# Layer norms, output stores and x1 transposes handled in quarters and halves, and the last head's value products placed inside an output-projection group

A Trainium2 kernel in raw Bass, reviewed for correctness before it was run.

## The reference

~~~python
import math, functools
import jax, jax.numpy as jnp
from jax import lax
import numpy as np
D_MODEL = 2048
BATCH = 1
SEQ = 256
DEPTH = 1
DEC_BATCH = 8
DEC_SEQ = 16
PAST_LEN = 128
CHUNK = 64
Q_BLOCK = 128
N_DIFF_HEADS = D_MODEL // 256
DIFF_QK_DIM = 64
DIFF_V_DIM = 2 * DIFF_QK_DIM
N_SB_HEADS = D_MODEL // 256
SB_HEAD_DIM = 128
DIFF_QK_COLS = N_DIFF_HEADS * 2 * DIFF_QK_DIM
DIFF_WIDTH = N_DIFF_HEADS * DIFF_V_DIM
SB_WIDTH = N_SB_HEADS * SB_HEAD_DIM
MIX_WIDTH = DIFF_WIDTH + SB_WIDTH
IN_SPLITS = (DIFF_QK_COLS, 2 * DIFF_QK_COLS, 2 * DIFF_QK_COLS + DIFF_WIDTH,
             2 * DIFF_QK_COLS + DIFF_WIDTH + SB_WIDTH,
             2 * DIFF_QK_COLS + DIFF_WIDTH + 2 * SB_WIDTH)
IN_COLS = 2 * DIFF_QK_COLS + DIFF_WIDTH + 3 * SB_WIDTH
PEER_HEADS = 8
PEER_N_KEYS = 128
PEER_EXPERTS = PEER_N_KEYS * PEER_N_KEYS
PEER_QUERY_DIM = 256
PEER_SUBKEY_DIM = PEER_QUERY_DIM // 2
PEER_TOPK = 16
PEER_TOKEN_BLOCK = 128
DEEPNORM_ALPHA = (2.0 * DEPTH) ** 0.25
DEEPNORM_BETA = (8.0 * DEPTH) ** -0.25
LN_EPS = 1e-5
SUBLN_EPS = 1e-5
kernel_name = "diff_stickbreak_peer_streaming_step"
def layer_norm(x, g, b):
    xf = x.astype(jnp.float32)
    mu = jnp.mean(xf, axis=-1, keepdims=True)
    var = jnp.mean(jnp.square(xf - mu), axis=-1, keepdims=True)
    return ((xf - mu) * lax.rsqrt(var + LN_EPS) * g + b).astype(x.dtype)
def alibi_slopes(n_heads):
    return jnp.exp2(-8.0 * (jnp.arange(n_heads, dtype=jnp.float32) + 1.0) / n_heads)
def diff_attention(q, q_pos, k, v, k_pos, lam, lam_init, subln_g):
    s = jnp.einsum('bqhcd,bkhcd->bhcqk', q.astype(jnp.float32), k.astype(jnp.float32)) * (DIFF_QK_DIM ** -0.5)
    dist = jnp.abs(q_pos[:, None] - k_pos[None, :]).astype(jnp.float32)
    bias = -alibi_slopes(N_DIFF_HEADS)[:, None, None, None] * dist
    mask = (k_pos[None, :] // CHUNK) <= (q_pos[:, None] // CHUNK)
    s = jnp.where(mask, s + bias, -jnp.inf)
    p = jax.nn.softmax(s, axis=-1)
    w = p[:, :, 0] - lam * p[:, :, 1]
    o = jnp.einsum('bhqk,bkhd->bqhd', w, v.astype(jnp.float32))
    o = o * lax.rsqrt(jnp.mean(o * o, axis=-1, keepdims=True) + SUBLN_EPS) * subln_g * (1.0 - lam_init)
    return o.astype(v.dtype)
def stick_breaking_attention(q, q_pos, k, v, k_pos):
    z = jnp.einsum('bqhd,bkhd->bhqk', q.astype(jnp.float32), k.astype(jnp.float32)) * (SB_HEAD_DIM ** -0.5)
    mask = k_pos[None, :] < q_pos[:, None]
    log_keep = jnp.where(mask, jax.nn.log_sigmoid(-z), 0.0)
    rev = lax.cumsum(log_keep, axis=3, reverse=True)
    later = jnp.concatenate([rev[..., 1:], jnp.zeros_like(rev[..., :1])], axis=-1)
    a = jnp.where(mask, jnp.exp(jax.nn.log_sigmoid(z) + later), 0.0)
    o = jnp.einsum('bhqk,bkhd->bqhd', a, v.astype(jnp.float32))
    return o.astype(v.dtype)
def sweep_query_blocks(fn, q, q_pos, k, v, k_pos):
    b, tq = q.shape[0], q.shape[1]
    if tq <= Q_BLOCK:
        return fn(q, q_pos, k, v, k_pos)
    nb = tq // Q_BLOCK
    qb = jnp.moveaxis(q.reshape((b, nb, Q_BLOCK) + q.shape[2:]), 1, 0)
    pb = q_pos.reshape(nb, Q_BLOCK)
    ob = lax.map(lambda a: fn(a[0], a[1], k, v, k_pos), (qb, pb))
    return jnp.moveaxis(ob, 0, 1).reshape((b, tq) + ob.shape[3:])
def peer_block(xb, w_q, subkeys, u_tab, v_tab):
    n = xb.shape[0]
    q = jnp.einsum('nd,de->ne', xb, w_q).reshape(n, PEER_HEADS, 2, PEER_SUBKEY_DIM)
    s = jnp.einsum('nhcd,hckd->nhck', q.astype(jnp.float32), subkeys.astype(jnp.float32))
    s1, i1 = lax.top_k(s[:, :, 0], PEER_TOPK)
    s2, i2 = lax.top_k(s[:, :, 1], PEER_TOPK)
    cand = (s1[..., :, None] + s2[..., None, :]).reshape(n, PEER_HEADS, PEER_TOPK * PEER_TOPK)
    cidx = (i1[..., :, None] * PEER_N_KEYS + i2[..., None, :]).reshape(n, PEER_HEADS, PEER_TOPK * PEER_TOPK)
    top, pos = lax.top_k(cand, PEER_TOPK)
    eidx = jnp.take_along_axis(cidx, pos, axis=-1)
    g = jax.nn.softmax(top, axis=-1)
    u = u_tab[eidx]
    act = jax.nn.gelu(jnp.einsum('nd,nhkd->nhk', xb, u).astype(jnp.float32), approximate=False) * g
    return jnp.einsum('nhk,nhkd->nd', act.astype(xb.dtype), v_tab[eidx])
def peer_ffn(x, w_q, subkeys, u_tab, v_tab):
    b, t, d = x.shape
    xf = x.reshape(b * t, d)
    n = xf.shape[0]
    pad = (-n) % PEER_TOKEN_BLOCK
    xp = jnp.pad(xf, ((0, pad), (0, 0))).reshape(-1, PEER_TOKEN_BLOCK, d)
    out = lax.map(lambda xb: peer_block(xb, w_q, subkeys, u_tab, v_tab), xp)
    return out.reshape(-1, d)[:n].reshape(b, t, d)
def trunk_layer(x, past, lam_init, w_in, w_out, lam_q1, lam_k1, lam_q2, lam_k2, subln_g,
                ln1_g, ln1_b, ln2_g, ln2_b, peer_w_q, peer_subkeys, peer_u, peer_v):
    b, t, _ = x.shape
    h = jnp.einsum('btd,de->bte', x, w_in)
    qd, kd, vd, qs, ks, vs = jnp.split(h, IN_SPLITS, axis=-1)
    qd = qd.reshape(b, t, N_DIFF_HEADS, 2, DIFF_QK_DIM)
    kd = kd.reshape(b, t, N_DIFF_HEADS, 2, DIFF_QK_DIM)
    vd = vd.reshape(b, t, N_DIFF_HEADS, DIFF_V_DIM)
    qs = qs.reshape(b, t, N_SB_HEADS, SB_HEAD_DIM)
    ks = ks.reshape(b, t, N_SB_HEADS, SB_HEAD_DIM)
    vs = vs.reshape(b, t, N_SB_HEADS, SB_HEAD_DIM)
    new_rows = (kd, vd, ks, vs)
    if past is None:
        past_len = 0
        kd_all, vd_all, ks_all, vs_all = new_rows
    else:
        past_len = past[0].shape[1]
        kd_all, vd_all, ks_all, vs_all = [jnp.concatenate([p, r], axis=1) for p, r in zip(past, new_rows)]
    q_pos = past_len + jnp.arange(t, dtype=jnp.int32)
    k_pos = jnp.arange(past_len + t, dtype=jnp.int32)
    lam = (jnp.exp(jnp.sum(lam_q1.astype(jnp.float32) * lam_k1.astype(jnp.float32)))
           - jnp.exp(jnp.sum(lam_q2.astype(jnp.float32) * lam_k2.astype(jnp.float32))) + lam_init)
    diff_fn = functools.partial(diff_attention, lam=lam, lam_init=lam_init, subln_g=subln_g)
    o_diff = sweep_query_blocks(diff_fn, qd, q_pos, kd_all, vd_all, k_pos)
    o_sb = sweep_query_blocks(stick_breaking_attention, qs, q_pos, ks_all, vs_all, k_pos)
    mixed = jnp.concatenate([o_diff.reshape(b, t, DIFF_WIDTH), o_sb.reshape(b, t, SB_WIDTH)], axis=-1)
    x = layer_norm(DEEPNORM_ALPHA * x + jnp.einsum('bte,ed->btd', mixed, w_out), ln1_g, ln1_b)
    x = layer_norm(DEEPNORM_ALPHA * x + peer_ffn(x, peer_w_q, peer_subkeys, peer_u, peer_v), ln2_g, ln2_b)
    return x, new_rows
def setup_inputs(seed: int = 0) -> dict:
    key = jax.random.key(seed)
    ks = jax.random.split(key, 32)
    f32 = jnp.float32
    def nrm(k, shape, scale):
        return jax.random.normal(k, shape, f32) * scale
    s_in = D_MODEL ** -0.5
    beta = DEEPNORM_BETA
    w_in = jnp.concatenate([
        nrm(ks[6], (DEPTH, D_MODEL, DIFF_QK_COLS), s_in),
        nrm(ks[7], (DEPTH, D_MODEL, DIFF_QK_COLS), s_in),
        nrm(ks[8], (DEPTH, D_MODEL, DIFF_WIDTH), s_in * beta),
        nrm(ks[9], (DEPTH, D_MODEL, SB_WIDTH), s_in),
        nrm(ks[10], (DEPTH, D_MODEL, SB_WIDTH), s_in),
        nrm(ks[11], (DEPTH, D_MODEL, SB_WIDTH), s_in * beta),
    ], axis=-1)
    return {
        "x_prompt": nrm(ks[0], (BATCH, SEQ, D_MODEL), 1.0),
        "x_sample": nrm(ks[1], (DEC_BATCH, DEC_SEQ, D_MODEL), 1.0),
        "cache_diff_k": nrm(ks[2], (DEPTH, DEC_BATCH, PAST_LEN, N_DIFF_HEADS, 2, DIFF_QK_DIM), 1.0),
        "cache_diff_v": nrm(ks[3], (DEPTH, DEC_BATCH, PAST_LEN, N_DIFF_HEADS, DIFF_V_DIM), beta),
        "cache_sb_k": nrm(ks[4], (DEPTH, DEC_BATCH, PAST_LEN, N_SB_HEADS, SB_HEAD_DIM), 1.0),
        "cache_sb_v": nrm(ks[5], (DEPTH, DEC_BATCH, PAST_LEN, N_SB_HEADS, SB_HEAD_DIM), beta),
        "w_in": w_in,
        "w_out": nrm(ks[12], (DEPTH, MIX_WIDTH, D_MODEL), MIX_WIDTH ** -0.5 * beta),
        "lam_q1": nrm(ks[13], (DEPTH, DIFF_QK_DIM), 0.1),
        "lam_k1": nrm(ks[14], (DEPTH, DIFF_QK_DIM), 0.1),
        "lam_q2": nrm(ks[15], (DEPTH, DIFF_QK_DIM), 0.1),
        "lam_k2": nrm(ks[16], (DEPTH, DIFF_QK_DIM), 0.1),
        "subln_g": 1.0 + nrm(ks[17], (DEPTH, DIFF_V_DIM), 0.02),
        "ln1_g": 1.0 + nrm(ks[18], (DEPTH, D_MODEL), 0.02),
        "ln1_b": nrm(ks[19], (DEPTH, D_MODEL), 0.02),
        "ln2_g": 1.0 + nrm(ks[20], (DEPTH, D_MODEL), 0.02),
        "ln2_b": nrm(ks[21], (DEPTH, D_MODEL), 0.02),
        "peer_w_q": nrm(ks[22], (DEPTH, D_MODEL, PEER_HEADS * PEER_QUERY_DIM), s_in),
        "peer_subkeys": nrm(ks[23], (DEPTH, PEER_HEADS, 2, PEER_N_KEYS, PEER_SUBKEY_DIM), PEER_SUBKEY_DIM ** -0.5),
        "peer_u": nrm(ks[24], (DEPTH, PEER_EXPERTS, D_MODEL), s_in * beta),
        "peer_v": nrm(ks[25], (DEPTH, PEER_EXPERTS, D_MODEL), beta),
    }
def reference(x_prompt, x_sample, cache_diff_k, cache_diff_v, cache_sb_k, cache_sb_v,
              w_in, w_out, lam_q1, lam_k1, lam_q2, lam_k2, subln_g,
              ln1_g, ln1_b, ln2_g, ln2_b, peer_w_q, peer_subkeys, peer_u, peer_v):
    y_prompt, y_sample = x_prompt, x_sample
    rows_p, rows_s = [], []
    for l in range(DEPTH):
        lam_init = 0.8 - 0.6 * math.exp(-0.3 * l)
        params = (w_in[l], w_out[l], lam_q1[l], lam_k1[l], lam_q2[l], lam_k2[l], subln_g[l],
                  ln1_g[l], ln1_b[l], ln2_g[l], ln2_b[l], peer_w_q[l], peer_subkeys[l], peer_u[l], peer_v[l])
        y_prompt, rp = trunk_layer(y_prompt, None, lam_init, *params)
        past = (cache_diff_k[l], cache_diff_v[l], cache_sb_k[l], cache_sb_v[l])
        y_sample, rs = trunk_layer(y_sample, past, lam_init, *params)
        rows_p.append(rp)
        rows_s.append(rs)
    new_diff_k_prompt = jnp.stack([r[0] for r in rows_p])
    new_diff_v_prompt = jnp.stack([r[1] for r in rows_p])
    new_sb_k_prompt = jnp.stack([r[2] for r in rows_p])
    new_sb_v_prompt = jnp.stack([r[3] for r in rows_p])
    new_diff_k_sample = jnp.stack([r[0] for r in rows_s])
    new_diff_v_sample = jnp.stack([r[1] for r in rows_s])
    new_sb_k_sample = jnp.stack([r[2] for r in rows_s])
    new_sb_v_sample = jnp.stack([r[3] for r in rows_s])
    return (y_prompt, y_sample, new_diff_k_prompt, new_diff_v_prompt, new_sb_k_prompt, new_sb_v_prompt,
            new_diff_k_sample, new_diff_v_sample, new_sb_k_sample, new_sb_v_sample)
_drawn_inputs = setup_inputs
def setup_inputs(seed=0):
    import zlib
    import numpy as np
    out = dict(_drawn_inputs(seed))
    spreads = {}
    factors = {'lam_k1': 3.155,
     'lam_k2': 2.995,
     'subln_g': 4.46,
     'ln2_g': 8.254,
     'ln2_b': 7.942,
     'cache_sb_k': 3.627}
    for name, (base, spread) in spreads.items():
        noise = np.random.default_rng([zlib.crc32(name.encode()), seed]).standard_normal(out[name].shape)
        drawn = base * np.exp(spread * noise) if base else spread * noise
        out[name] = __import__('jax').numpy.asarray(drawn.astype(out[name].dtype))
    for name, factor in factors.items():
        out[name] = (out[name] * factor).astype(out[name].dtype)
    return out
~~~

## The kernel before

This version passed the check below.

Parts that the change does not touch are left out, as marked.

~~~python
import math
from contextlib import ExitStack
from functools import partial
import concourse.bass as bass
from concourse import mybir
F32 = mybir.dt.float32
F32R = mybir.dt.float32r
I32 = mybir.dt.int32
U32 = mybir.dt.uint32
ALU = mybir.AluOpType
ACT = mybir.ActivationFunctionType
AX_X = mybir.AxisListType.X
P = 128
D = 2048
DT = D // P
NB = 3
T = NB * P
H = 8
STREAMS, FRAMES = 8, 16
CHUNK = 64
DIFF_SCALE = 64 ** -0.5
SB_SCALE = 128 ** -0.5
LAM_INIT = 0.8 - 0.6 * math.exp(0.0)
ALPHA = 2.0 ** 0.25
EPS = 1e-5
KEYS = 128
K = 16
EXPERTS = KEYS * KEYS
HIDDEN = 1e30
LOW = -3e38
ROW = 2048
UNIT = ROW // 2
UNITS = 12
HIGH_UNITS = 4
X_PARTS = 4
U_SLOTS = V_SLOTS = 4
DIAGS = V_SLOTS
HEADS = NB * H
GROUPS = ((0,), (1, 2))
OUT_ORDER = ((0, 0), (1, 0), (2, 0), (0, 1), (1, 1), (2, 1), (0, 2), (0, 3), (1, 2), (1, 3), (2, 2), (2, 3),
             (3, 0), (3, 1), (3, 2), (3, 3))
LANES = 4
def build(nc, x_t, x_rows, w_heads, kd_cache, ks_cache, vd_cache, vs_cache, w_out, lam_vecs, subln,
          ln1, ln2, w_q, subkeys, peer_u, peer_v, y_out, kd_out, ks_out, v_out):
    ctx = ExitStack()
    with ctx:
        def sb(name, shape, dt=F32):
            return ctx.enter_context(nc.sbuf_tensor(name, shape, dt))
        def sem(name):
            return ctx.enter_context(nc.semaphore(name))
        with ExitStack() as rounded:
            arena_r, x1_r, ln_rows_r = (
                rounded.enter_context(nc.sbuf_tensor(name, shape, F32R))
# ... lines 54 to 156 left out
        bank = [ctx.enter_context(nc.psum_tensor(f"bank{i}", [P, 512], F32)) for i in range(8)]
# ... lines 158 to 183 left out
        def sems(name):
            return [sem(f"{name}_block0"), sem(f"{name}_blocks12")]
        wo_loaded = [sem(f"wo_loaded{i}") for i in range(4)]
        wq_loaded = [sem(f"wq_loaded{i}") for i in range(4)]
        pair_loaded = [sem(f"pair_loaded{i}") for i in range(2)]
        wo_used, out_projected, residual_ready, stats_ready = map(
            sems, ("wo_used", "out_projected", "residual_ready", "stats_ready"))
        ln1_step, ln1_sd, ln1_scaled, ln1_done = map(sems, ("ln1_step", "ln1_sd", "ln1_scaled", "ln1_done"))
        x1_transposed, x1T_copied = sems("x1_transposed"), sems("x1T_copied")
        query_done = sems("query_done")
        query_copied, key_scored, key_copied = (
            [[sem(f"{name}_group{g}_head{i}") for i in range(2)] for g in range(2)]
            for name in ("query_copied", "key_scored", "key_copied"))
        half_read, topk_step, over_ready, expo_ready, gates_ready = map(
            sems, ("half_read", "topk_step", "over_ready", "expo_ready", "gates_ready"))
        idx_copied = sem("idx_copied")
        u_loaded = [sem(f"u_loaded{i}") for i in range(U_SLOTS)]
        v_loaded = [sem(f"v_loaded{i}") for i in range(V_SLOTS)]
        u_dotted, gelu_ready, coef_ready, diag_ready, v_added = (
            sem("u_dotted"), sem("gelu_ready"), sem("coef_ready"), sem("diag_ready"), sem("v_added"))
        ln2_stats = sem("ln2_stats")
        ln2_step, ln2_weighted, ln2_sd, ln2_scaled, y_ready, y_stored = (
            sem("ln2_step"), sem("ln2_weighted"), sem("ln2_sd"), sem("ln2_scaled"), sem("y_ready"), sem("y_stored"))
        block = ctx.enter_context(nc.Block())
        LEAD = 1
        POOL_CONSTS = 35
        waits_passed = {"dve": sem("dve_waits_passed"), "pool": sem("pool_waits_passed")}
        def wait_apart(eng, who, signal, value):
            eng.wait_ge(signal, value)
            eng.sem_inc(waits_passed[who], 1)
        @block.sync
        def _(sp):
            def load_qk(h, first=0):
                for s in range(first, 4):
                    if not isinstance(h, int) or h > 0:
                        sp.wait_ge(qk_projected, (h - 1) * 4 + s + 1)
                    sp.dma_start(w_slot[s], w_heads[h, :, s * ROW:(s + 1) * ROW]).then_inc(w_loaded[s], 16)
            def load_v(h):
                if not isinstance(h, int) or h > 0:
                    sp.wait_ge(v_projected, (h - 1) * NB + NB)
                sp.dma_start(flat[:, 10 * ROW:12 * ROW], w_heads[h, :, 4 * ROW:6 * ROW]).then_inc(w_loaded[4], 16)
            def load_past(h, part):
# ... lines 226 to 257 left out
            sp.wait_ge(v_projected, NB * H)
            sp.dma_start(x1[:, :, :], x_rows).then_inc(rows_loaded, 16)
            for i in range(2):
                sp.dma_start(wq_slot[i], w_q[i]).then_inc(wq_loaded[i], 16)
            for i in range(4, len(OUT_ORDER)):
                if i == 8:
                    sp.dma_start(ln_rows[:, :, :], ln1).then_inc(ln_loaded, 16)
                load_out(i)
            sp.wait_ge(values_done, H)
# ... lines 267 to 270 left out
                sp.dma_start(wq_slot[i], w_q[i]).then_inc(wq_loaded[i], 16)
            with sp.Fori(1, 4) as j:
                for i in range(4):
                    sp.wait_ge(query_done[0], (j - 1) * 4 + i + 1)
                    sp.dma_start(wq_slot[i], w_q[j * 4 + i]).then_inc(wq_loaded[i], 16)
            for i in range(2):
                sp.wait_ge(query_done[0], 3 * 4 + i + 1)
                sp.dma_start(w_pair[i], w_out[i]).then_inc(pair_loaded[i], 16)
            with sp.Fori(1, 8) as n:
                for i in range(2):
                    sp.wait_ge(wo_used[1], (n - 1) * 2 + i + 1)
                    sp.dma_start(w_pair[i], w_out[n * 2 + i]).then_inc(pair_loaded[i], 16)
            for i in range(2):
                sp.wait_ge(wo_used[1], 14 + i + 1)
                sp.dma_start(w_pair[i], w_q[i]).then_inc(pair_loaded[i], 16)
            sp.wait_ge(ln1_done[1], 2)
            sp.dma_start(ln_rows[:, :, :], ln2).then_inc(ln_loaded, 16)
            with sp.Fori(1, 8) as n:
                for i in range(2):
                    sp.wait_ge(query_done[1], (n - 1) * 2 + i + 1)
                    sp.dma_start(w_pair[i], w_q[n * 2 + i]).then_inc(pair_loaded[i], 16)
            for b in range(NB):
                sp.wait_ge(y_ready, b + 1)
                sp.dma_start(y_out[b], normed).then_inc(y_stored, 16)
            sp.wait_ge(y_stored, 16 * NB)
        @block.gpsimd
        def _(pool):
            n = [0]
            def const(ins):
                n[0] += 1
                ins.then_inc(pool_init, 1)
                pool.wait_ge(pool_init, n[0])
            def hide(tile, fill, pattern, base, mult, op=ALU.is_ge):
                const(pool.affine_select(out=tile, in_=tile, pattern=pattern, compare_op=op, fill=fill,
                                         base=base, channel_multiplier=mult))
            def only_own_stream(tile, fill):
                t = tile.rearrange("p (b j) -> p b j", b=STREAMS)
                hide(t, fill, [[-FRAMES, STREAMS], [0, FRAMES]], 0, 1)
                hide(t, fill, [[FRAMES, STREAMS], [0, FRAMES]], FRAMES - 1, -1)
            const(pool.memset(qd_half[0][64:P, :], 0.0))
# ... lines 311 to 327 left out
            hide(dist[:, 1, :], 0.0, [[1, 256]], -P, -1)
            const(pool.tensor_tensor(dist[:, 1, :], dist[:, 1, :], ramp[:, :], ALU.add))
            const(pool.tensor_copy(dist[:, 0, P:256], dist[:, 1, P:256]))
            only_own_stream(dist[:, 0, P:256], HIDDEN)
# ... lines 332 to 402 left out
        def _(act):
# ... lines 404 to 436 left out
            def attend(h, ahead):
# ... lines 438 to 442 left out
                for b in range(NB):
                    act.wait_ge(min_ready, h * NB + b + 1)
                    lo = P if b == 1 else 0
                    for c in range(2):
                        act.activation(probs[:, b, c, lo:256], probs[:, b, c, lo:256], ACT.Exp,
                                       bias=row_min[:, b, c:c + 1], scale=-1.0,
                                       accum_out=row_sum[:, b, c:c + 1]).then_inc(probs_ready, 1)
                if ahead:
# ... lines 451 to 453 left out
                act.wait_ge(soft_ready, h * 2 + 1)
                act.activation(soft, soft, ACT.Ln, bias=1.0).then_inc(soft_ready, 1)
                if ahead:
                    round_w(h + 1, 6)
# ... lines 458 to 472 left out
                act.wait_ge(values_done, h + 1)
                for kind in range(2):
                    act.activation(mixedT[0][:, h + kind * H, :], oT_ps[kind][:, 0:P], ACT.Copy)\
                       .then_inc(oT_copied, 1)
                    act.activation(mixedT[1][:, h + kind * H, :], oT_ps[kind][:, P:T], ACT.Copy)\
                       .then_inc(oT_copied, 1)
                if ahead:
# ... lines 480 to 496 left out
            act.wait_ge(oT_copied, 4 * H + LEAD)
            for j in range(6):
                act.activation(squares[:, j * 512:(j + 1) * 512], mixed_diff[j], ACT.Square).then_inc(squared, 1)
            for j in range(6):
                act.wait_ge(meaned, j + 1)
                act.activation(squares[:, j * 512:(j + 1) * 512], bank[j % 5][:, :], ACT.Sqrt,
                               bias=eps[:, :]).then_inc(rms_ready, 1)
            def ln1_deviation(grp):
                b0, b1 = GROUPS[grp][0], GROUPS[grp][-1] + 1
                act.wait_ge(ln1_step[grp], 1)
                act.activation(stdev[:, b0:b1], moments[:, b0:b1, 1], ACT.Sqrt, bias=eps[:, :])\
                   .then_inc(ln1_sd[grp], 1)
            def ln1_scale(grp):
                act.wait_ge(ln1_step[grp], 3)
                for b in GROUPS[grp]:
                    act.activation(x1[:, b, :], x1[:, b, :], ACT.Identity, scale=rstd[:, b:b + 1],
                                   bias=shift[:, b:b + 1]).then_inc(ln1_scaled[grp], 1)
            def copy_x1T(grp):
                for i in range(len(GROUPS[grp])):
                    for j in range(4):
                        act.wait_ge(x1_transposed[grp], i * 4 + j + 1)
                        act.activation(x1T[grp][:, 4 * j:4 * j + 4, i * P:(i + 1) * P],
                                       bank[4 + j][:, :].rearrange("p (t n) -> p t n", t=4),
                                       ACT.Copy).then_inc(x1T_copied[grp], 1)
            def copy_query(grp, j, i):
                n = len(GROUPS[grp]) * P
                act.wait_ge(query_done[grp], j * 4 + 2 * i + 2)
                act.activation(queryT[:, i, 0:2 * n], bank[4 + i][:, 0:2 * n], ACT.Copy)\
                   .then_inc(query_copied[grp][i], 1)
            def copy_keys(grp, j, i):
                nb = len(GROUPS[grp])
                act.wait_ge(key_scored[grp][i], j + 1)
# ... lines 529 to 554 left out
            def spread(g, quarter):
                if quarter == 0:
                    act.wait_ge(coef_ready, g + 1)
                for k in range(4 * quarter, 4 * quarter + 4):
                    act.wait_ge(v_added, g * K + k + 1)
                    act.activation(diag[:, k % DIAGS, :], ident[:, :], ACT.Copy, scale=coef[:, g, k:k + 1])\
                       .then_inc(diag_ready, 1)
            def spread_all(g):
                for quarter in range(4):
                    spread(g, quarter)
            def ln2_scale(b):
                act.wait_ge(ln2_step, b * 3 + 1)
                act.activation(stdev[:, b:b + 1], moments[:, b, 1:2], ACT.Sqrt, bias=eps[:, :]).then_inc(ln2_sd, 1)
                act.wait_ge(ln2_step, b * 3 + 3)
                if b > 0:
                    act.wait_ge(y_stored, 16 * b)
                for j in range(4):
                    act.activation(normed[:, j * 512:(j + 1) * 512], bank[4 * (b % 2) + j][:, :], ACT.Identity,
                                   scale=rstd[:, b:b + 1], bias=shift[:, b:b + 1]).then_inc(ln2_scaled, 1)
            activate(0)
            spread(0, 0)
            for i in range(2):
                copy_keys(0, 3, i)
            for quarter in range(1, 4):
                spread(0, quarter)
            for g in range(2):
                if g:
                    spread_all(g)
                gate_numerators(0, g + 2)
                activate(g + 1)
            spread_all(2)
# ... lines 586 to 623 left out
        def _(pe):
# ... lines 625 to 696 left out
            def turn(h):
# ... lines 698 to 703 left out
                mm.then_inc(transposed, 1)
            def values(h, kind):
                if kind == 0:
                    pe.wait_ge(wT_copied, h * 3 + 3)
                    pe.wait_ge(v_evacuated, h * NB + NB)
                pe.wait_ge(past_loaded[2 + kind], h * 16 + 16)
                past = (vd_past, vs_past)[kind]
                o = oT_ps[kind]
                d = slice(kind * P, (kind + 1) * P)
                past0, own0, own1, past2, own2 = ((0, 1, 2, 3, 4), (6, 7, 5, 8, 9))[kind]
                pe.matmul(o[:, 0:P], v_new[:, 0, d], weightsT[:, own0, :], start=True, stop=False,
                          skip_group_check=True)
                for j in range(STREAMS):
                    own = slice(j * FRAMES, (j + 1) * FRAMES)
                    pe.matmul(o[:, own], past[:, j, :], weightsT[:, past0, own], start=False,
                              stop=(j == STREAMS - 1), skip_group_check=True)
# ... lines 720 to 723 left out
                mm = pe.matmul(o[:, 2 * P:T], v_new[:, 2, d], weightsT[:, own2, :], start=False, stop=True,
                               skip_group_check=True)
                if kind == 1:
                    mm.then_inc(values_done, 1)
            for s in range(4):
# ... lines 729 to 732 left out
            with pe.Fori(0, H - 1) as h:
                own_scores(h)
                project_qk(h + 1, 0, {2 * j: partial(stream_scores, h, j) for j in range(STREAMS)})
                project_qk(h + 1, 1, {1: partial(past_scores, h)})
                project_qk(h + 1, 2)
                project_qk(h + 1, 3)
                turn(h)
                project_v(h + 1, 0)
                values(h, 0)
                project_v(h + 1, 1)
                values(h, 1)
                project_v(h + 1, 2)
            def project_out(grp, g, slot, banks, between={}):
                for i, out in enumerate(banks):
                    for e in range(4):
                        mm = pe.matmul(out[:, :], mixedT[grp][:, ((g + 2) % 4) * 4 + e, i * P:(i + 1) * P],
                                       slot[:, e * 512:(e + 1) * 512], start=(g == 0 and e == 0),
                                       stop=(g == 3 and e == 3))
                        for step in between.get(e, ()):
                            step()
                        if e == 3 and g == 3 and i + 1 < len(banks):
                            mm.then_inc(out_projected[grp], 1)
                mm.then_inc(wo_used[grp], 1)
            def turn_x1(grp):
                for i, b in enumerate(GROUPS[grp]):
                    pe.wait_ge(ln1_done[grp], i + 1)
                    for j in range(4):
                        if i:
                            pe.wait_ge(x1T_copied[grp], j + 1)
                        for t in range(4):
                            mm = pe.transpose(bank[4 + j][:, t * P:(t + 1) * P],
                                              x1[:, b, (4 * j + t) * P:(4 * j + t + 1) * P], ident[:, :])
                        mm.then_inc(x1_transposed[grp], 1)
            def project_query(grp, j, i, c, slot):
                n = len(GROUPS[grp]) * P
                if c == 0:
                    pe.wait_ge(query_copied[grp][i], j + LEAD)
                for t in range(DT):
                    mm = pe.matmul(bank[4 + i][:, c * n:(c + 1) * n], slot[:, t * P:(t + 1) * P], x1T[grp][:, t, :],
                                   start=(t == 0), stop=(t == DT - 1))
                mm.then_inc(query_done[grp], 1)
            def score_keys(grp, j, i):
                nb = len(GROUPS[grp])
# ... lines 776 to 782 left out
                mm.then_inc(key_scored[grp][i], 1)
            def project_block0(i, between={}):
                chunk, g = OUT_ORDER[i]
                pe.wait_ge(wo_loaded[i % 4], (i // 4) * 16 + 16)
                project_out(0, g, w_slot[i % 4], [bank[5 + chunk % 3]], between)
            def mean_of_squares(j):
                pe.wait_ge(squared, j + 1)
                if j == 5:
                    pe.wait_ge(rms_ready, 1)
                pe.matmul(bank[j % 5][:, :], mean_mat[:, :], squares[:, j * 512:(j + 1) * 512], start=True,
                          stop=True).then_inc(meaned, 1)
            own_scores(H - 1)
            pe.wait_ge(v_evacuated, NB * H)
            streams = [partial(stream_scores, H - 1, j) for j in range(STREAMS)]
            project_block0(0, {0: streams[0:3], 1: streams[3:6], 2: streams[6:8]})
            past_scores(H - 1)
            project_block0(1)
            project_block0(2)
            turn(H - 1)
            for kind in range(2):
                values(H - 1, kind)
            pe.wait_ge(oT_copied, 4 * H + LEAD)
            project_block0(3)
            for j in range(2):
                mean_of_squares(j)
            project_block0(4)
            project_block0(5)
            for j in range(2, 6):
                mean_of_squares(j)
            pe.wait_ge(diff_normed, 2)
            for i in range(6, len(OUT_ORDER)):
                if i == 12:
                    pe.wait_ge(residual_ready[0], 1)
                project_block0(i)
            pe.wait_ge(rms_ready, 6)
            turn_x1(0)
# ... lines 819 to 827 left out
            def start_block(b):
                for j in range(4):
                    pe.matmul(bank[4 * (b % 2) + j][:, :], ident_alpha[:, :], x1[:, b, j * 512:(j + 1) * 512],
                              start=True, stop=False, skip_group_check=True)
            def add_rows(g, quarter, half):
                for k in range(4 * quarter, 4 * quarter + 4):
                    pe.wait_ge(diag_ready, g * K + k + 1)
                    pe.wait_ge(v_loaded[k % V_SLOTS], (g * (K // V_SLOTS) + k // V_SLOTS) * 16 + 16)
                    for j in range(4):
                        mm = pe.matmul(bank[4 * half + j][:, :], diag[:, k % DIAGS, :],
                                       v_row[k % V_SLOTS][:, j * 512:(j + 1) * 512], start=False, stop=True,
                                       skip_group_check=True)
# ... lines 840 to 871 left out
            with pe.Fori(H, 2 * H) as g:
                for quarter in range(4):
                    add_rows(g, quarter, 1)
            pe.wait_ge(ln2_scaled, 4)
            start_block(2)
            with pe.Fori(2 * H, HEADS) as g:
# ... lines 878 to 880 left out
        def _(dve):
# ... lines 882 to 899 left out
            for i in range(2):
                dve.tensor_tensor_reduce(lam_prod[:, i, :], lam_in[:, 2 * i, :], lam_in[:, 2 * i + 1, :], 1.0, 0.0,
                                         ALU.mult, ALU.add, lam_dot[:, i:i + 1]).then_inc(dve_init, 1)
            dve.wait_ge(pool_init, POOL_CONSTS)
            dve.tensor_scalar(frame_i[:, :], frame_i[:, :], FRAMES - 1, None, ALU.bitwise_and).then_inc(dve_init, 1)
            dve.wait_ge(dve_init, 3)
            dve.tensor_copy(frame_f[:, :], frame_i[:, :]).then_inc(dve_init, 1)
            dve.tensor_scalar(gain8[:, :], gain[:, :], 1.0 - LAM_INIT, None, ALU.mult).then_inc(dve_init, 1)
            dve.wait_ge(dve_init, 5)
            dve.tensor_scalar(dist[:, 0, 0:P], dist[:, 0, 0:P], frame_f[:, 0:1], None, ALU.add).then_inc(dve_init, 1)
            dve.wait_ge(act_init, 1)
            dve.tensor_tensor(lam_diff[:, :], lam_exp[:, 1:2], lam_exp[:, 0:1], ALU.subtract).then_inc(dve_init, 1)
            dve.wait_ge(dve_init, 7)
            dve.tensor_scalar(neg_lam[:, :], lam_diff[:, :], -LAM_INIT, None, ALU.add).then_inc(dve_init, 1)
            dve.wait_ge(dve_init, 8)
            def attend(h, ahead):
# ... lines 916 to 919 left out
                for b in range(NB):
                    lo = P if b == 1 else 0
                    d = dist[:, min(b, 1):min(b, 1) + 1, lo:256].to_broadcast([P, 2, 256 - lo])
                    dve.scalar_tensor_tensor(
                        out=probs[:, b, :, lo:256], in0=d, scalar=slopes[:, bass.ds(h, 1)],
                        in1=diff_ps[b].rearrange("p (c n) -> p c n", c=2), op0=ALU.mult,
                        op1=ALU.subtract).then_inc(scores_read, 1)
                dve.scalar_tensor_tensor(out=logit[:, 0:512], in0=stick02_ps, scalar=SB_SCALE,
                                         in1=stick_mask[:, 0:512], op0=ALU.mult, op1=ALU.add).then_inc(scores_read, 1)
                dve.scalar_tensor_tensor(out=logit[:, 512:640], in0=stick1_ps, scalar=SB_SCALE,
                                         in1=stick_mask[:, 512:640], op0=ALU.mult, op1=ALU.add)\
                   .then_inc(scores_read, 1)
                for b in range(NB):
# ... lines 933 to 935 left out
                dve.wait_ge(scores_read, h * 5 + 5)
                dve.scalar_tensor_tensor(out=soft, in0=logit, scalar=-1.0, in1=logit, op0=ALU.mult,
                                         op1=ALU.min).then_inc(neg_abs_ready, 1)
                dve.wait_ge(probs_ready, h * 6 + 6)
                dve.reciprocal(row_inv[:, :, :], row_sum[:, :, :]).then_inc(inv_ready, 1)
                dve.wait_ge(inv_ready, h * 2 + 1)
                dve.tensor_scalar(lam_inv[:, :, :], row_inv[:, :, 1:2], neg_lam[:, 0:1], None, ALU.mult)\
                   .then_inc(inv_ready, 1)
                dve.wait_ge(transposed, h + LEAD)
                for b in range(NB):
                    lo = P if b == 1 else 0
                    w = weights[:, (0, 2, 3)[b]:(2, 3, 5)[b], :].rearrange("p s n -> p (s n)")
                    dve.tensor_scalar(w, probs[:, b, 0, lo:256], row_inv[:, b, 0:1], None, ALU.mult)\
                       .then_inc(half_weights, 1)
                dve.wait_ge(inv_ready, h * 2 + 2)
                for b in range(NB):
# ... lines 952 to 954 left out
                    dve.scalar_tensor_tensor(out=w, in0=probs[:, b, 1, lo:256], scalar=lam_inv[:, b, 0:1], in1=w,
                                             op0=ALU.mult, op1=ALU.add).then_inc(weights_ready, 1)
                dve.wait_ge(soft_ready, h * 2 + 2)
                dve.scalar_tensor_tensor(out=soft, in0=logit, scalar=0.0, in1=soft, op0=ALU.max, op1=ALU.add)\
                   .then_inc(softplus_ready, 1)
                dve.wait_ge(softplus_ready, h + 1)
                dve.wait_ge(sticks_ready, h + LEAD)
                for lo, hi in ((0, 256), (256, 512), (512, 640)):
                    back = slice(hi - 1, lo - 1 if lo else None, -1)
                    dve.tensor_tensor_scan(suffix[:, back], soft[:, back], zeros[:, 0:hi - lo], 0.0, ALU.add,
                                           ALU.add).then_inc(suffix_ready, 1)
                dve.wait_ge(suffix_ready, h * 3 + 3)
                dve.tensor_tensor(suffix, logit, suffix, ALU.subtract).then_inc(exponent_ready, 1)
                if ahead:
                    for u in range(6, UNITS):
                        low_w(h + 1, u)
            with dve.Fori(0, H - 1) as h:
                attend(h, True)
            attend(H - 1, False)
            for j in range(6):
                cols = slice(j * 512, (j + 1) * 512)
                dve.wait_ge(rms_ready, j + 1)
                dve.reciprocal(squares[:, cols], squares[:, cols]).then_inc(rms_inv, 1)
                dve.wait_ge(rms_inv, j + 1)
                dve.scalar_tensor_tensor(out=mixed_diff[j], in0=mixed_diff[j], scalar=gain8[:, 0:1],
                                         in1=squares[:, cols], op0=ALU.mult, op1=ALU.mult).then_inc(diff_normed, 1)
            def x1_chunk(b, n):
                return x1[:, b, :].rearrange("p (n c) -> p n c", n=4)[:, n, :]
            def add_residual(grp, n, banks, groups):
                nb = len(banks)
                for i, out in enumerate(banks):
                    b = GROUPS[grp][i]
                    if i + 1 < nb:
                        dve.wait_ge(out_projected[grp], n * (nb - 1) + i + 1)
                    else:
                        dve.wait_ge(wo_used[grp], groups)
                    dve.scalar_tensor_tensor(out=x1_chunk(b, n), in0=x1_chunk(b, n), scalar=ALPHA, in1=out[:, :],
                                             op0=ALU.mult, op1=ALU.add).then_inc(residual_ready[grp], 1)
                for i in range(nb):
                    b = GROUPS[grp][i]
                    dve.wait_ge(residual_ready[grp], n * nb + i + 1)
                    dve.bn_stats(stats[:, b, n, :], x1_chunk(b, n)).then_inc(stats_ready[grp], 1)
            def ln1_moments(grp):
                dve.wait_ge(stats_ready[grp], 4 * len(GROUPS[grp]))
                for b in GROUPS[grp]:
                    ins = dve.bn_aggr(moments[:, b, :], stats[:, b, :, :].rearrange("p n s -> p (n s)"))
                ins.then_inc(ln1_step[grp], 1)
            def ln1_shift(grp):
                b0, b1 = GROUPS[grp][0], GROUPS[grp][-1] + 1
                dve.wait_ge(ln1_sd[grp], 1)
                dve.reciprocal(rstd[:, b0:b1], stdev[:, b0:b1]).then_inc(ln1_step[grp], 1)
                dve.wait_ge(ln1_step[grp], 2)
                dve.scalar_tensor_tensor(out=shift[:, b0:b1], in0=moments[:, b0:b1, 0], scalar=-1.0,
                                         in1=rstd[:, b0:b1], op0=ALU.mult, op1=ALU.mult).then_inc(ln1_step[grp], 1)
            def ln1_affine(grp, i):
                b = GROUPS[grp][i]
                dve.wait_ge(ln_loaded, 16)
                dve.wait_ge(ln1_scaled[grp], i + 1)
                dve.tensor_tensor(x1[:, b, :], x1[:, b, :], ln_rows[:, 0, :], ALU.mult).then_inc(ln1_step[grp], 1)
                dve.wait_ge(ln1_step[grp], 4 + i)
                dve.tensor_tensor(x1[:, b, :], x1[:, b, :], ln_rows[:, 1, :], ALU.add).then_inc(ln1_done[grp], 1)
            dve.wait_ge(rows_loaded, 16)
            for n in range(4):
                add_residual(0, n, [bank[5 + n % 3]], OUT_ORDER.index((n, 3)) + 1)
            ln1_moments(0)
            ln1_shift(0)
            ln1_affine(0, 0)
            STEPS = {0: 45, 1: 75}
            def choose(grp, j, rows=None):
                nb = len(GROUPS[grp])
                nl = 2 * nb
                PER = STEPS[grp]
                n = [0]
                def ahead(ins):
                    n[0] += 1
                    ins.then_inc(topk_step[grp], 1)
# ... lines 1031 to 1058 left out
                ahead(dve.tensor_tensor(
                    cand, half_top[:, 0, 0:nl, :].rearrange("p l (i o) -> p l i o", o=1).to_broadcast(wide),
                    half_top[:, 1, 0:nl, :].rearrange("p l (o j) -> p l o j", o=1).to_broadcast(wide), ALU.add))
                settle()
                dve.wait_ge(half_read[grp], j + 1 + LEAD)
# ... lines 1064 to 1099 left out
                for c in range(2):
                    ahead(dve.tensor_reduce(picked[:, c, 0:nl, :], sums[:, c, 0:nl], AX_X, ALU.add))
                settle()
                ahead(dve.scalar_tensor_tensor(out=expert_f[:, 0:nl, :], in0=picked[:, 0, 0:nl, :],
                                               scalar=float(KEYS), in1=picked[:, 1, 0:nl, :], op0=ALU.mult,
                                               op1=ALU.add))
                if rows:
                    rows(every=True)
                dve.wait_ge(expo_ready[grp], j + 1)
                ahead(dve.tensor_reduce(expo_sum[:, 0:nl], expo[:, 0:nl, :], AX_X, ALU.add))
                settle()
                def place(tile):
                    if grp == 0:
                        return tile[:, 0:H, :].rearrange("p (h b) k -> p h b k", b=1)[:, bass.ds(j * 2, 2), :, :]
                    return tile[:, H:HEADS, :].rearrange("p (b h) k -> p h b k", b=nb)[:, bass.ds(j * 2, 2), :, :]
                def split(tile):
                    return tile.rearrange("p (h b) k -> p h b k", b=nb)
                ahead(dve.tensor_copy(place(expert), split(expert_f[:, 0:nl, :])))
                ahead(dve.reciprocal(expo_inv[:, 0:nl], expo_sum[:, 0:nl]))
                settle()
                ahead(dve.tensor_tensor(expo_out[:, 0:nl, :], expo[:, 0:nl, :],
                                        expo_inv[:, 0:nl].rearrange("p (l o) -> p l o", o=1)
                                        .to_broadcast([P, nl, K]), ALU.mult))
                settle()
                assert n[0] == PER, n[0]
                dve.tensor_copy(place(gate), split(expo_out[:, 0:nl, :])).then_inc(gates_ready[grp], 1)
            choose(0, 0)
            def dot(b, g, k):
                slot = k % U_SLOTS
                dve.wait_ge(u_loaded[slot], (g * (K // U_SLOTS) + k // U_SLOTS) * 16 + 16)
                dve.tensor_tensor_reduce(u_row[slot], u_row[slot], x1[:, b, :], 1.0, 0.0, ALU.mult, ALU.add,
                                         dots[:, k:k + 1]).then_inc(u_dotted, 1)
            def dots_of(b, g, k0=0, k1=K):
# ... lines 1133 to 1136 left out
            def weigh(g):
                dve.wait_ge(gelu_ready, g + 1)
                dve.tensor_tensor(coef[:, g, :], gelu[:, :], gate[:, g, :], ALU.mult).then_inc(coef_ready, 1)
            def dots_and_choice(b, g, grp, j):
                at = [0]
# ... lines 1142 to 1147 left out
                dve.wait_ge(gates_ready[grp], j + 1)
                weigh(g)
            def ln2(b):
                half = b % 2
                dve.wait_ge(v_added, (b + 1) * H * K + V_SLOTS)
                for j in range(4):
                    dve.bn_stats(stats[:, b, j, :], bank[4 * half + j][:, :]).then_inc(ln2_stats, 1)
                dve.wait_ge(ln2_stats, 4 * (b + 1))
                dve.bn_aggr(moments[:, b, :], stats[:, b, :, :].rearrange("p n s -> p (n s)")).then_inc(ln2_step, 1)
                dve.wait_ge(ln2_sd, b + 1)
                dve.reciprocal(rstd[:, b:b + 1], stdev[:, b:b + 1]).then_inc(ln2_step, 1)
                dve.wait_ge(ln2_step, b * 3 + 2)
                dve.scalar_tensor_tensor(out=shift[:, b:b + 1], in0=moments[:, b, 0:1], scalar=-1.0,
                                         in1=rstd[:, b:b + 1], op0=ALU.mult, op1=ALU.mult).then_inc(ln2_step, 1)
                dve.wait_ge(ln_loaded, 32)
                dve.wait_ge(ln2_scaled, 4 * (b + 1))
                dve.tensor_tensor(normed, normed, ln_rows[:, 0, :], ALU.mult).then_inc(ln2_weighted, 1)
                dve.wait_ge(ln2_weighted, b + 1)
                dve.tensor_tensor(normed, normed, ln_rows[:, 1, :], ALU.add).then_inc(y_ready, 1)
            def dots_choice_residual(g):
                dots_and_choice(0, g, 0, g + 1)
                add_residual(1, g, [bank[4], bank[5]], g * 4 + 4)
            dots_choice_residual(0)
            with dve.Fori(1, 3) as g:
                dots_choice_residual(g)
            dots_of(0, 3)
            weigh(3)
            add_residual(1, 3, [bank[4], bank[5]], 4 * 4)
            ln1_moments(1)
            dots_of(0, 4, 0, 4)
            ln1_shift(1)
            dots_of(0, 4, 4, 8)
            ln1_affine(1, 0)
            dots_of(0, 4, 8, 12)
# ... lines 1182 to 1201 left out
def kernel(x_prompt, x_sample, cache_diff_k, cache_diff_v, cache_sb_k, cache_sb_v, w_in, w_out, lam_q1, lam_k1,
# ... lines 1203 to 1208 left out
    w = a(w_in)[0]
    cols = lambda k: w[:, k * 1024:(k + 1) * 1024].reshape(DT, P, H, P).transpose(2, 1, 0, 3)
    qd, kd, vd, qs, ks, vs = (cols(k) for k in range(6))
    w_heads = np.concatenate([z.reshape(H, P, ROW) for z in (qd, kd, qs, ks)]
                             + [np.concatenate([vd, vs], axis=3).reshape(H, P, 2 * ROW)], axis=2)
# ... lines 1214 to 1235 left out
    for name, z in ins.items():
        arrays[name] = np.ascontiguousarray(z)
        args.append(nc.dram_tensor(name, z.shape, F32, kind="ExternalInput").ap())
    for name, shape in outs.items():
        args.append(nc.dram_tensor(name, shape, F32, kind="ExternalOutput").ap())
# ... lines 1241 to 1251 left out
~~~

## The change

The change shortens the serial stretches around the two layer norms. ScalarE and VectorE hand LN1 and LN2 rows over in 512-column quarters, TensorE transposes each LN1 quarter as soon as it is final, and the result is stored in two 1024-column halves. On TensorE the last head's transposes move ahead of the third output-projection group. The last head's value products are issued between that group's matmuls, so the projection covers the wait for the copied weights.

~~~diff
--- before.py
+++ after.py
@@ -206,8 +206,10 @@
             sem("ln2_step"), sem("ln2_weighted"), sem("ln2_sd"), sem("ln2_scaled"), sem("y_ready"), sem("y_stored"))
         block = ctx.enter_context(nc.Block())
         LEAD = 1
         POOL_CONSTS = 35
+        def x1_chunk(b, n):
+            return x1[:, b, :].rearrange("p (n c) -> p n c", n=4)[:, n, :]
         waits_passed = {"dve": sem("dve_waits_passed"), "pool": sem("pool_waits_passed")}
         def wait_apart(eng, who, signal, value):
             eng.wait_ge(signal, value)
             eng.sem_inc(waits_passed[who], 1)
@@ -282,18 +284,20 @@
                     sp.dma_start(w_pair[i], w_out[n * 2 + i]).then_inc(pair_loaded[i], 16)
             for i in range(2):
                 sp.wait_ge(wo_used[1], 14 + i + 1)
                 sp.dma_start(w_pair[i], w_q[i]).then_inc(pair_loaded[i], 16)
-            sp.wait_ge(ln1_done[1], 2)
+            sp.wait_ge(ln1_done[1], 4 * 2)
             sp.dma_start(ln_rows[:, :, :], ln2).then_inc(ln_loaded, 16)
             with sp.Fori(1, 8) as n:
                 for i in range(2):
                     sp.wait_ge(query_done[1], (n - 1) * 2 + i + 1)
                     sp.dma_start(w_pair[i], w_q[n * 2 + i]).then_inc(pair_loaded[i], 16)
             for b in range(NB):
-                sp.wait_ge(y_ready, b + 1)
-                sp.dma_start(y_out[b], normed).then_inc(y_stored, 16)
-            sp.wait_ge(y_stored, 16 * NB)
+                for half in range(2):
+                    cols = slice(half * D // 2, (half + 1) * D // 2)
+                    sp.wait_ge(y_ready, 4 * b + 2 * half + 2)
+                    sp.dma_start(y_out[b][:, cols], normed[:, cols]).then_inc(y_stored, 16)
+            sp.wait_ge(y_stored, 32 * NB)
         @block.gpsimd
         def _(pool):
             n = [0]
             def const(ins):
@@ -508,10 +512,11 @@
                    .then_inc(ln1_sd[grp], 1)
             def ln1_scale(grp):
                 act.wait_ge(ln1_step[grp], 3)
                 for b in GROUPS[grp]:
-                    act.activation(x1[:, b, :], x1[:, b, :], ACT.Identity, scale=rstd[:, b:b + 1],
-                                   bias=shift[:, b:b + 1]).then_inc(ln1_scaled[grp], 1)
+                    for q in range(4):
+                        act.activation(x1_chunk(b, q), x1_chunk(b, q), ACT.Identity, scale=rstd[:, b:b + 1],
+                                       bias=shift[:, b:b + 1]).then_inc(ln1_scaled[grp], 1)
             def copy_x1T(grp):
                 for i in range(len(GROUPS[grp])):
                     for j in range(4):
                         act.wait_ge(x1_transposed[grp], i * 4 + j + 1)
@@ -566,9 +571,9 @@
                 act.wait_ge(ln2_step, b * 3 + 1)
                 act.activation(stdev[:, b:b + 1], moments[:, b, 1:2], ACT.Sqrt, bias=eps[:, :]).then_inc(ln2_sd, 1)
                 act.wait_ge(ln2_step, b * 3 + 3)
                 if b > 0:
-                    act.wait_ge(y_stored, 16 * b)
+                    act.wait_ge(y_stored, 32 * b)
                 for j in range(4):
                     act.activation(normed[:, j * 512:(j + 1) * 512], bank[4 * (b % 2) + j][:, :], ACT.Identity,
                                    scale=rstd[:, b:b + 1], bias=shift[:, b:b + 1]).then_inc(ln2_scaled, 1)
             activate(0)
@@ -754,10 +759,10 @@
                             mm.then_inc(out_projected[grp], 1)
                 mm.then_inc(wo_used[grp], 1)
             def turn_x1(grp):
                 for i, b in enumerate(GROUPS[grp]):
-                    pe.wait_ge(ln1_done[grp], i + 1)
                     for j in range(4):
+                        pe.wait_ge(ln1_done[grp], 4 * i + j + 1)
                         if i:
                             pe.wait_ge(x1T_copied[grp], j + 1)
                         for t in range(4):
                             mm = pe.transpose(bank[4 + j][:, t * P:(t + 1) * P],
@@ -796,12 +801,10 @@
             streams = [partial(stream_scores, H - 1, j) for j in range(STREAMS)]
             project_block0(0, {0: streams[0:3], 1: streams[3:6], 2: streams[6:8]})
             past_scores(H - 1)
             project_block0(1)
-            project_block0(2)
             turn(H - 1)
-            for kind in range(2):
-                values(H - 1, kind)
+            project_block0(2, {1: [partial(values, H - 1, 0)], 2: [partial(values, H - 1, 1)]})
             pe.wait_ge(oT_copied, 4 * H + LEAD)
             project_block0(3)
             for j in range(2):
                 mean_of_squares(j)
@@ -977,10 +980,8 @@
                 dve.reciprocal(squares[:, cols], squares[:, cols]).then_inc(rms_inv, 1)
                 dve.wait_ge(rms_inv, j + 1)
                 dve.scalar_tensor_tensor(out=mixed_diff[j], in0=mixed_diff[j], scalar=gain8[:, 0:1],
                                          in1=squares[:, cols], op0=ALU.mult, op1=ALU.mult).then_inc(diff_normed, 1)
-            def x1_chunk(b, n):
-                return x1[:, b, :].rearrange("p (n c) -> p n c", n=4)[:, n, :]
             def add_residual(grp, n, banks, groups):
                 nb = len(banks)
                 for i, out in enumerate(banks):
                     b = GROUPS[grp][i]
@@ -1008,12 +1009,15 @@
                                          in1=rstd[:, b0:b1], op0=ALU.mult, op1=ALU.mult).then_inc(ln1_step[grp], 1)
             def ln1_affine(grp, i):
                 b = GROUPS[grp][i]
                 dve.wait_ge(ln_loaded, 16)
-                dve.wait_ge(ln1_scaled[grp], i + 1)
-                dve.tensor_tensor(x1[:, b, :], x1[:, b, :], ln_rows[:, 0, :], ALU.mult).then_inc(ln1_step[grp], 1)
-                dve.wait_ge(ln1_step[grp], 4 + i)
-                dve.tensor_tensor(x1[:, b, :], x1[:, b, :], ln_rows[:, 1, :], ALU.add).then_inc(ln1_done[grp], 1)
+                for q in range(4):
+                    dve.wait_ge(ln1_scaled[grp], 4 * i + q + 1)
+                    dve.tensor_tensor(x1_chunk(b, q), x1_chunk(b, q), ln_rows[:, 0, q * 512:(q + 1) * 512],
+                                      ALU.mult).then_inc(ln1_step[grp], 1)
+                    dve.wait_ge(ln1_step[grp], 3 + 4 * i + q + 1)
+                    dve.tensor_tensor(x1_chunk(b, q), x1_chunk(b, q), ln_rows[:, 1, q * 512:(q + 1) * 512],
+                                      ALU.add).then_inc(ln1_done[grp], 1)
             dve.wait_ge(rows_loaded, 16)
             for n in range(4):
                 add_residual(0, n, [bank[5 + n % 3]], OUT_ORDER.index((n, 3)) + 1)
             ln1_moments(0)
@@ -1159,12 +1163,16 @@
                 dve.wait_ge(ln2_step, b * 3 + 2)
                 dve.scalar_tensor_tensor(out=shift[:, b:b + 1], in0=moments[:, b, 0:1], scalar=-1.0,
                                          in1=rstd[:, b:b + 1], op0=ALU.mult, op1=ALU.mult).then_inc(ln2_step, 1)
                 dve.wait_ge(ln_loaded, 32)
-                dve.wait_ge(ln2_scaled, 4 * (b + 1))
-                dve.tensor_tensor(normed, normed, ln_rows[:, 0, :], ALU.mult).then_inc(ln2_weighted, 1)
-                dve.wait_ge(ln2_weighted, b + 1)
-                dve.tensor_tensor(normed, normed, ln_rows[:, 1, :], ALU.add).then_inc(y_ready, 1)
+                for q in range(4):
+                    cols = slice(q * 512, (q + 1) * 512)
+                    dve.wait_ge(ln2_scaled, 4 * b + q + 1)
+                    dve.tensor_tensor(normed[:, cols], normed[:, cols], ln_rows[:, 0, cols], ALU.mult)\
+                       .then_inc(ln2_weighted, 1)
+                    dve.wait_ge(ln2_weighted, 4 * b + q + 1)
+                    dve.tensor_tensor(normed[:, cols], normed[:, cols], ln_rows[:, 1, cols], ALU.add)\
+                       .then_inc(y_ready, 1)
             def dots_choice_residual(g):
                 dots_and_choice(0, g, 0, g + 1)
                 add_residual(1, g, [bank[4], bank[5]], g * 4 + 4)
             dots_choice_residual(0)
~~~

## The check

The check is the build for the chip, then a run in the instruction-level simulator with its race detector on. The run must end, and the outputs must be finite and agree with the reference within bounds. The ways it can end:

A. it passes
B. a data race: two accesses to the same memory (SBUF, PSUM or DRAM) that nothing orders, a PSUM bank conflict among them
C. a semaphore race: a wait that different increments can meet, or an increment or clear that is not ordered with a wait and can change what the wait sees
D. deadlock or hang: instructions wait on each other for ever, whether the build finds the cycle, the simulator stops, or the run times out
E. NaN or inf turns up in an output or on the way
F. wrong values: finite, but they differ from the reference by more than the check allows
G. a read of memory that was never written or still holds another tile's data, or an access out of bounds
H. the build refuses the kernel: no space, an operand or instruction that the hardware rules do not allow, or a check of the builder such as low-precision accumulation
I. the chip stops the program with an error

## The review, before the run

**Value products inside `project_block0(2, ...)`.** This is the place that deserves the least trust, because part of the code around it is not shown.
- **Banks.** `OUT_ORDER[2]` is `(2, 0)`, so the group writes `bank[7]`. It stays open until g=3, as do banks 5 and 6. The earlier version already ran `turn(H - 1)` and both `values` calls, with their `start=True`, while banks 5 to 7 held open partial sums, and it passed. So `oT_ps` and the transpose target lie outside banks 5 to 7, and no has-written bits are cleared by the new order.
- **Semaphore attachment.** `mm` in `project_out` is a local. After e=3 it is the projection matmul, so `wo_used[0]` still rises once per group and in order.
- **Early `values_done`.** It now reaches H before the e=3 matmul, which reads `mixedT[0][:, 11, :]` and `w_slot[2]`.
  - ScalarE then writes `mixedT` slots 7 and 15, which are different columns.
  - `squares` must already be disjoint from `w_slot[2]`, since `load_out(6)` refills that slot while `squares` is live.
  - SP reaches `sp.wait_ge(values_done, H)` only after issuing `load_out(15)`, long after this group.
- **Hang.** `turn` and `values` need the softmax weights, `wT_copied`, `v_evacuated` and `past_loaded`. The visible SP code between the x rows and the `values_done` wait holds no past loads, so none of these sits behind `wo_used[0]` reaching 3. `wo_loaded[2]` does not depend on `turn`.

**LN1 counts.**
- `ln1_scaled` rises 4 per block, and VectorE waits `4 * i + q + 1`.
- `ln1_step` is 1 after the moments, 2 after the reciprocal and 3 after the shift. The multiply for (i, q) makes it 4+4i+q, which equals the waited `3 + 4 * i + q + 1`.
- `ln1_done` ends at 4 for group 0 and 8 for group 1. SP waits `4 * 2` before it overwrites `ln_rows`, so every LN1 read is finished.

**LN1 data.** Transposes of chunk j read columns (4j)·128 to (4j+4)·128, which is 512j to 512j+512, exactly quarter j. TensorE waits `4 * i + j + 1`. ScalarE, VectorE and TensorE may all be inside one block at once, but on disjoint quarters. After the j=3 wait the whole block is final, so `project_query`, `start_block` and the later dot products stay ordered as before.

**LN1 PSUM.** `turn_x1` may start writing its banks `bank[4 + j]` after only the first quarter. That increment still follows every `add_residual` read, through `stats_ready`, `ln1_step` and `ln1_scaled`. For group 0, `pe.wait_ge(rms_ready, 6)` covers bank 4. For block 2, `x1T_copied` still protects each bank.

**LN2 and stores.**
- `ln2_scaled` was already 4 per block, and the new waits are `4 * b + q + 1`.
- `ln2_weighted` and `y_ready` rise 4 per block. Half 0 waits 4b+2 and half 1 waits 4b+4, so each store reads only finished columns.
- Two stores share `y_stored`. The Trainium skill's DMA page warns that in-flight DMAs on one semaphore can meet a partial count. Here the only waits are for totals: `32 * b` on ScalarE and `32 * NB` = 96 on SP. Stores of block b cannot be issued until ScalarE has passed `32 * b`, so 32 can only mean that both halves landed.
- `pe.wait_ge(ln2_scaled, 4)` keeps its meaning.

**Shapes and scope.** `x1_chunk(b, q)` and the `ln_rows` slices are both [128, 512]. Moving the helper outward only makes it visible to ScalarE. `half * D // 2` gives 0 and 1024. The values computed are unchanged, and no buffer is read earlier than its write.

**Remaining doubt.** A wait on `ln1_done`, `ln1_scaled` or `y_ready` in the lines left out could still hold an old count. The visible producers and consumers form complete chains without one.

Chances: A 0.89, B 0.04, C 0.02, D 0.02, E 0.00, F 0.01, G 0.01, H 0.01, I 0.00.

Forecast: A.

## The result

The version passed the check.

## Which parts matter

Each of these was run through the same check:

- the change without its part at lines 286 to 295 (from `sp.wait_ge(ln1_done[1], 2)`) of the kernel before: failed with a data race ("RaceCondition: Single-core race (core 0) / WRITE(ln_rows) without proper synchronization with prior op READ(ln_rows) which is DVE instruction #682, but this WRITE is only synchronized with DVE instructions through #681. The current op is SDMA packets on HWDGE queue of SP (qSPDynamicHW) engines 0,1,2,3,4,5,6,7,8,9,10,11,12,13,14,15 (#131 on engine 0). / Prior Instruction I-7050 : DVE TensorTensor wait:S[ln1_scaled_blocks12]>=3 out=[dt.float32@x1_set+3072:[[6144, 128], [1, 512]]] in=[dt.float32@x1_set+3072:[[6144, 128], [1, 512]], dt.float32@ln_rows_set+10")
- the change without its part at lines 512 to 570 (from `act.activation(x1[:, b, :], x1[:, b, :], ACT.Identity, scale=rstd[:, b`) of the kernel before: deadlocked ("DeadlockException: Deadlock detected! / simulate(): machine quiescent with 40 timeline(s) still parked — deadlock: /   core 0 I-3194: parked on SemWait { wait: SyncWait { sync_type: semaphore, id: 184, ant_name: Some("x1_transposed_block0"), wait_mode: sem_ge_imm, wait_value: Some(2), wait_reg: None }, receive_overhead_ns: 8 }")
- the change without its part at lines 1012 to 1166 (from `dve.wait_ge(ln1_scaled[grp], i + 1)`) of the kernel before: failed with a data race ("RaceCondition: Single-core race (core 0) / READ(x1) without proper synchronization with prior op WRITE(x1) which is Activation instruction #316, but this READ is only synchronized with Activation instructions through #315. / Prior Instruction I-3191 : ACT Activation out=[dt.float32@x1_set+512:[[6144, 128], [1, 512]]] in=[dt.float32@x1_set+512:[[6144, 128], [1, 512]], dt.float32@shift_set:[[3, 128], [1, 1]], dt.float32@rstd_set:[[3, 128], [1, 1]], 0] func=ActivationFunctionType.Identity  update:S[ln1_scaled_block0]++1")

## Why

**The finer counts agree on every engine.** LN1 now passes each block in four quarters, and four engines count them.
- ScalarE raises `ln1_scaled[grp]` once per quarter. VectorE waits `4 * i + q + 1`.
- VectorE's multiply for (i, q) brings `ln1_step` to 4+4i+q, the value waited for by `dve.wait_ge(ln1_step[grp], 3 + 4 * i + q + 1)`. The base of 3 comes from the moments, the reciprocal and the shift.
- The add raises `ln1_done`. TensorE waits `4 * i + j + 1`, and its four transposes for j read columns 512j to 512j+512, exactly that quarter.

Three runs, each with one part left out, show how these edges carry the kernel.

**SP left at the old counts: a race on `ln_rows`.** With `sp.wait_ge(ln1_done[1], 2)`, SP goes ahead after two quarters of block 1. The tool names as unordered a VectorE read waiting on `ln1_scaled_blocks12` >= 3, at `x1_set+3072`. With 2048 columns per block, 3072 is block 1, column 1024: i=0, q=2, the first read that a count of 2 does not cover. Two blocks give eight increments, so `4 * 2` covers them all.

**ScalarE left at the old counts: a deadlock.** In code order:
- ScalarE raises `ln1_scaled[0]` once in `ln1_scale`. In `copy_x1T` it takes j=0, then parks at j=1 on `x1_transposed_block0` >= 2, the printed wait.
- TensorE in `turn_x1` finishes j=0 and needs `ln1_done[0]` >= 2 for j=1.
- VectorE finishes q=0 and needs `ln1_scaled[0]` >= 2 for q=1.

ScalarE waits for TensorE, and TensorE for VectorE. VectorE waits for an increment that the unsplit `ln1_scale` never makes.

**VectorE left at the old counts: a race on `x1`.** The wait `i + 1` is met by the first quarter, but the old multiply reads the whole block. The tool names ScalarE's write at `x1_set+512`, block 0's second quarter.

**LN2 and the stores.** VectorE raises `y_ready` four times per block, in order. The half stores wait for 4b+2 and 4b+4, so each reads finished columns. Two stores add 32 to `y_stored`. ScalarE waits `32 * b`, and block b's stores cannot be issued before that wait has passed, so the full count means that both halves landed. A ScalarE wait left at `16 * b` could let block 1 overwrite `normed` while a block 0 store still reads it (not run by itself). The runs for SP and ScalarE also reverted store code, but each reports an LN1 failure first.

**TensorE's transposes.** A wait left at `i + 1` would let later transposes of block 0 start after its first quarter alone (not run).

**Value products inside the projection group.** `project_block0(2, ...)` keeps `bank[7]` open. The version before also ran `turn(H - 1)` and both `values` calls while `bank[7]` held an open sum, and it passed. `turn(H - 1)` stands before the group in TensorE's order. Had it stayed behind, `pe.wait_ge(wT_copied, h * 3 + 3)` would probably have parked TensorE ahead of the transposes that the copies need (not run). The steps run at e=1 and e=2, and `mm` in `project_out` is local, so `wo_used` still rises on the e=3 matmul.

**Not settled.** No run leaves the TensorE parts out, so the reordering rests on the full pass and on code partly not printed. The store counts rest on the full pass and on counting. No timing is shown.

## On a chip

No chip run is shown, and nothing shown tells whether the finer steps save time. The Trainium skill's page "VectorE: DVE Perf Modes" gives VectorE and ScalarE a fixed extra latency per instruction that reads SBUF on trn2, so cutting a 2048-column step into four pays that cost four times against the overlap gained.

## The review in hindsight

The review was right. What decided it was carrying each finer count from producer to consumer: `ln1_scaled` at four per block, `ln1_step` at 4+4i+q, and SP's wait at `4 * 2` "before it overwrites `ln_rows`, so every LN1 read is finished". The runs with a part left out bear out those edges: a race on `ln_rows` without the SP part, a deadlock without the ScalarE part, and a race on `x1` without the VectorE part.

For the stores, the review showed that two transfers on `y_stored` are waited for only as a total, and that block b's stores come after ScalarE's `32 * b` wait. That closes the partial-count danger instead of only naming it.

It gave the least trust to the value products inside `project_block0(2, ...)`. No run takes that part out, so the ranking is neither confirmed nor refuted. Its bank argument is sound: the version before already ran `values` with `bank[7]` open and passed. The remaining doubt, an old count in lines left out, showed no failure in the check.

## What to carry to other kernels

When a step is cut into finer pieces, list every engine that raises or waits on its semaphores and change them together. In the runs above, a waiter left at the old count passed too early and raced, and a producer left at the old count starved its waiters and hung. Include the distant waiter that reuses a buffer, such as SP's reload of `ln_rows`, since its old number is still reachable and only means less. When several DMAs share a semaphore, wait only for the full total of those issued, and check that no further DMA on that semaphore can be issued before the wait has passed or its issuer has itself waited for that total: the Trainium skill's page "DMA: Bandwidth & Descriptors" says a partial count does not tell which bytes have landed, and that a later DMA's early completions can fill the count.
